# A change to a kernel

A Trainium2 kernel in raw Bass for eight cores. Each change is traced through the code before it is run; then its result is given, and at the end why.

## The inputs

From the reference program:

~~~python
D_MODEL = 1024
BATCH = 8
SEQ = 2048
DEPTH = 1
A_WIDTH = D_MODEL // 2
A_GROUPS = 8
A_GROUP_DIM = A_WIDTH // A_GROUPS
CHUNK = 128
B_WIDTH = D_MODEL // 2
HYENA_ORDER = 2
SHORT_CONV = 3
FILTER_EMB = 33
FILTER_HIDDEN = 64
N_DIRS = 2
DECAY_TARGET = 1e-2
FAST_DECAY_PCT = 0.3
SLOW_DECAY_PCT = 1.5
DECAY_SHIFT = 0.05
N_BRANCHES = 2
D_FF = 4 * D_MODEL
EPS = 1e-6
IN_COLS = 2 * A_WIDTH + (HYENA_ORDER + 1) * B_WIDTH + N_BRANCHES * D_MODEL
def setup_inputs(seed: int = 0) -> dict:
    key = jax.random.key(seed)
    ks = jax.random.split(key, 32)
    nrm = lambda k, s, sc: jax.random.normal(k, s, jnp.float32) * sc
    gain = lambda k, s: 1.0 + 0.02 * jax.random.normal(k, s, jnp.float32)
    Dp = DEPTH
    return {
        "x": nrm(ks[0], (BATCH, SEQ, D_MODEL), 1.0),
        "g_pre_mix": gain(ks[1], (Dp, D_MODEL)),
        "w_in": nrm(ks[2], (Dp, D_MODEL, IN_COLS), D_MODEL ** -0.5),
        "a_v_gain": gain(ks[3], (Dp, A_WIDTH)),
        "a_w_s": nrm(ks[4], (Dp, A_GROUPS, CHUNK, CHUNK), CHUNK ** -0.5),
        "a_b_s": gain(ks[5], (Dp, A_GROUPS, CHUNK)),
        "w_out_a": nrm(ks[6], (Dp, A_WIDTH, D_MODEL), A_WIDTH ** -0.5),
        "b_conv_w": nrm(ks[7], (Dp, SHORT_CONV, (HYENA_ORDER + 1) * B_WIDTH), SHORT_CONV ** -0.5),
        "b_conv_b": nrm(ks[8], (Dp, (HYENA_ORDER + 1) * B_WIDTH), 0.02),
        "b_filt_w1": nrm(ks[9], (Dp, FILTER_EMB, FILTER_HIDDEN), FILTER_EMB ** -0.5),
        "b_filt_b1": nrm(ks[10], (Dp, FILTER_HIDDEN), 0.02),
        "b_filt_f1": gain(ks[11], (Dp, FILTER_HIDDEN)),
        "b_filt_w2": nrm(ks[12], (Dp, FILTER_HIDDEN, FILTER_HIDDEN), FILTER_HIDDEN ** -0.5),
        "b_filt_b2": nrm(ks[13], (Dp, FILTER_HIDDEN), 0.02),
        "b_filt_f2": gain(ks[14], (Dp, FILTER_HIDDEN)),
        "b_filt_w3": nrm(ks[15], (Dp, FILTER_HIDDEN, HYENA_ORDER * N_DIRS * B_WIDTH), FILTER_HIDDEN ** -0.5),
        "b_skip": nrm(ks[16], (Dp, HYENA_ORDER, B_WIDTH), 1.0),
        "w_out_b": nrm(ks[17], (Dp, B_WIDTH, D_MODEL), B_WIDTH ** -0.5),
        "w_o": nrm(ks[18], (Dp, D_MODEL, D_MODEL), D_MODEL ** -0.5),
        "g_post_mix": gain(ks[19], (Dp, D_MODEL)),
        "g_pre_ffn": gain(ks[20], (Dp, D_MODEL)),
        "w_ff1": nrm(ks[21], (Dp, D_MODEL, D_FF), D_MODEL ** -0.5),
        "w_ff2": nrm(ks[22], (Dp, D_FF, D_MODEL), D_FF ** -0.5),
        "g_post_ffn": gain(ks[23], (Dp, D_MODEL)),
    }
~~~

## The kernel

This version passes the check below. Parts that the changes do not touch are left out, as marked.

~~~python
import math
from contextlib import ExitStack
import numpy as np
import ml_dtypes
import concourse.bass as bass
import concourse.mybir as mybir
from concourse.bass_utils import run_bass_kernel_spmd
F32 = mybir.dt.float32
BF16 = mybir.dt.bfloat16
AF = mybir.ActivationFunctionType
ALU = mybir.AluOpType
L = 2048
# ... lines 13 to 15 left out
KB = 1024
# ... lines 17 to 20 left out
S_SS1, S_MV, S_BN, S_PW, S_M, S_H, S_F, S_FB1, S_FB2, S_F16 = 0, 32, 64, 76, 80, 96, 112, 128, 129, 130
# ... lines 22 to 36 left out
def build_program():
# ... lines 38 to 57 left out
    sel_d = dt_in("sel", [34, 2, 128], BF16)
    tabS_d = dt_in("tabS", [128, 7, 128], BF16)
    FT_d = dt_in("FT", [128, 32, 256], BF16)
# ... lines 61 to 73 left out
    with ExitStack() as es:
        ARENA = 204 * KB
        AR = es.enter_context(nc.sbuf_tensor("arena", [128, ARENA // 2], BF16))
        PS = es.enter_context(nc.psum_tensor("ps", [128, 8, 512], F32))
# ... lines 78 to 80 left out
        stats = es.enter_context(nc.sbuf_tensor("stats", [128, 136], F32))
# ... lines 82 to 86 left out
        def view(off, shape, dtype):
            esz = 4 if dtype == F32 else 2
            n = math.prod(shape[1:])
            assert off % 4 == 0 and off + n * esz <= ARENA
            ap = AR[0:shape[0], off // 2: off // 2 + n * esz // 2]
            if dtype != BF16:
                ap = ap.bitcast(dtype)
            if len(shape) == 3:
                ap = ap.rearrange("p (a b) -> p a b", a=shape[1])
            elif len(shape) == 4:
                ap = ap.rearrange("p (a b c) -> p a b c", a=shape[1], b=shape[2])
            return ap
# ... lines 99 to 101 left out
        def sem(name):
            return es.enter_context(nc.semaphore(name))
        def sems(name, n):
            return [sem("%s%d" % (name, b)) for b in range(n)]
        psb = lambda b: PS[:, b, :]
        pspair = lambda s: PS[:, 2 * s:2 * s + 2, :].rearrange("p a b -> p (a b)")
        psp = lambda b: PS[:, b:b + 2, :].rearrange("p a b -> p (a b)")
        psT = lambda b, k: PS[:, b, :].bitcast(BF16)[:, 0:k * 128].rearrange("p (k t) -> p k t", k=k)
        stc = lambda c: stats[:, c:c + 1]
        cpc = lambda c: colp[:, c:c + 1]
        xnT = view(0, [128, 8, L], BF16)
        FT = view(32 * KB, [128, 32, 256], BF16)
# ... lines 114 to 134 left out
        fb = [stats[:, S_FB1:S_FB1 + 1], stats[:, S_FB2:S_FB2 + 1]]
        fc = [colp[:, C_F1:C_F1 + 1], stats[:, S_F16:S_F16 + 1]]
        hr = ring(48, 4, [128, 2, 2 * 512], BF16)
        sqr = ring(160, 2, [128, 1024], BF16)
        fE = ring(84, 2, [128, 512], F32)
        fsum = [view(o * KB, [128, 512], F32) for o in (196, 200)]
        stA = ring(180, 3, [128, 1024], BF16)
        skipRow, sdRow, skP = ring(164, 3, [2, 512], F32)
        skipHL = view(198 * KB, [34, 512], BF16)
        sel = view(202 * KB, [34, 2, 128], BF16)
        HY_COL = [2048, 1024, 1536]
        hwb = [view(o * KB, [128, 8, 512], BF16) for o in (112, 120, 112)]
        hpc = ring(128, 3, [128, 1024], F32)
        hob = ring(140, 2, [128, L], BF16)
        z_tok = view(96 * KB, [128, NT, 512], BF16)
        x1_tok = view(80 * KB, [128, NT, 512], BF16)
        x2_tok = view(96 * KB, [128, NT, 512], BF16)
        HY_DST = [z_tok, x1_tok, x2_tok]
        Az = ring(148, 4, [128, 2, 512], BF16)
        Ak = ring(156, 4, [128, 2, 512], BF16)
        KS = ring(164, 2, [128, 2, 512], F32)
        Pr = ring(172, 2, [128, 2, 512], BF16)
# ... lines 157 to 162 stand in the diff
        bsel = view(203 * KB, [104, 512], BF16)
        y_aT = view(112 * KB, [128, 4, L], BF16)
        wbU = view(64 * KB, [128, 8, 512], BF16)
        wbV = view(72 * KB, [128, 8, 512], BF16)
        guv = ring(128, 3, [128, 1024], F32)
        wsT = view(200 * KB, [128, 8, 128], BF16)
        vnb = ring(140, 4, [128, 512], BF16)
        ya = ring(144, 3, [128, 512], BF16)
        mergedT = view(148 * KB, [128, 8, L], BF16)
        woa, wob = ring(80, 2, [128, 4, D], BF16)
        wg = ring(180, 2, [128, 8, 2, 128], BF16)
        sga = ring(64, 2, [128, 512], F32)
        sgb = ring(68, 2, [128, 512], F32)
        m1 = ring(72, 2, [128, 512], F32)
        m2 = ring(76, 2, [128, 512], F32)
        wo = view(128 * KB, [128, 8, D], BF16)
        GpmRow = view(144 * KB, [128, D], F32)
        rowP2 = view(188 * KB, [128, 2048], F32)
        GpreRow, GpfRow = rowP2[:, 0:1024], rowP2[:, 1024:2048]
        wff2 = view(0, [128, 32, D], BF16)
        fT = view(64 * KB, [128, 32, 512], BF16)
        w1b = [view(o * KB, [128, 8, 256], BF16) for o in (196, 200, 184)]
        hnT = mergedT
        tmp = ring(112, 4, [128, D], F32)
        hsb = ring(180, 2, [128, D], BF16)
        hv = [view((96 + 4 * i if i < 4 else 4 * i - 16) * KB, [128, D], F32) for i in range(NT)]
        consts, small_ld, norm_ld, filt_ld = sem("consts"), sem("small_ld"), sem("norm_ld"), sem("filt_ld")
        skip_ld, tab_ld, w3_ld = map(sem, ("skip_ld", "tab_ld", "w3_ld"))
        xt_ld = sems("xt_ld", 8)
        s1_sq, s1_xs, s1_tr, s1_cp = map(sem, ("s1_sq", "s1_xs", "s1_tr", "s1_cp"))
        n_sd, n_rs = sem("n_sd"), sem("n_rs")
        f_wa, f_wm, f_wp, f_p1, f_p2, f_a, f_sin, f_e, f_q, f_hs = map(
            sem, ("f_wa", "f_wm", "f_wp", "f_p1", "f_p2", "f_a", "f_sin", "f_e", "f_q", "f_hs"))
        f_hp, f_E, f_h, f_sq, f_ss, f_nm, f_A, f_Ae, f_sd, f_nr, f_sk, f_nc, f_cs = map(
            sem, ("f_hp", "f_E", "f_h", "f_sq", "f_ss", "f_nm", "f_A", "f_Ae", "f_sd", "f_nr", "f_sk", "f_nc", "f_cs"))
        stA_st = sems("stA_st", 3)
        hy_wb = sems("hy_wb", 3)
        hy_ed, hy_ee, hy_p, hy_pc, hy_e, hy_w, hy_o, hy_ob, hy_t, hy_cp = map(
            sem, ("hy_ed", "hy_ee", "hy_p", "hy_pc", "hy_e", "hy_w", "hy_o", "hy_ob", "hy_t", "hy_cp"))
        st_p, st_e = sem("st_p"), sem("st_e")
# ... lines 203 to 212 stand in the diff
            sem, ("g_ya", "g_yb", "g_pa", "g_pb", "g_sa", "g_sb", "g_m1", "g_m2", "g_m"))
        wff1_cv, wff2_cv = sem("wff1_cv"), sem("wff2_cv")
        wff2_ld = sems("wff2_ld", 4)
        w1b_ld = sems("w1b_ld", 3)
        hv_ld = sems("hv_ld", 4)
        m_p, m_sq, p_sd, p_rs, m_tmp, m_h, h_sq, h_sd, h_rs, h_sb, h_t, h_cp = map(
            sem, ("m_p", "m_sq", "p_sd", "p_rs", "m_tmp", "m_h", "h_sq", "h_sd", "h_rs", "h_sb", "h_t", "h_cp"))
        f1_p, f1_r, f1_f, f2_p, o_tmp, o_w = map(
            sem, ("f1_p", "f1_r", "f1_f", "f2_p", "o_tmp", "o_w"))
        out_st, h_st = sems("out_st", 4), sems("h_st", 6)
        def wait_past(e, s, n):
            if n > 0:
                e.wait_ge(s, n)
        def wait_stores(e, ring_sems, n):
            for b in range(len(ring_sems)):
                wait_past(e, ring_sems[b], 16 * ring_count(n, b, len(ring_sems)))
        def sync_program(sp):
            def store_A(a, dst):
                sp.dma_start(out=dst, in_=stA[a % 3]).then_inc(stA_st[a % 3], 16)
            def load_Ak(o, q):
                m = 16 * o + q
                wait_past(sp, lp_k, 2 * (m - 3))
                sp.dma_start(out=Ak[m % 4], in_=rows_of(Dk[o], q)).then_inc(Ak_ld[m % 4], 16)
# ... lines 236 to 263 left out
            for i in range(NT):
                wait_past(sp, xt_ld[i % 8], 16 * (i // 8))
                sp.dma_start(out=xt[i], in_=x[i * 128:(i + 1) * 128, :]).then_inc(xt_ld[i % 8], 16)
                if i == 3:
# ... lines 268 to 270 left out
                    sp.dma_start(out=sel, in_=sel_d).then_inc(norm_ld, 16)
# ... lines 272 to 316 left out
            sp.wait_ge(a_t, NT)
# ... lines 318 to 374 left out
        def gpsimd_program(pl):
            def projection(g):
                for hf in range(2):
                    c0 = HY_COL[g] + hf * 256
                    pl.dma_start(out=hwb[g][:, :, hf * 256:(hf + 1) * 256], in_=w_in_v[:, :, c0:c0 + 256]
                                 ).then_inc(hy_wb[g], 16)
            def convert_ff1(n0, n1):
                for fp in range(n0, n1):
                    pl.dma_start(out=wff1s_d[fp].rearrange("p (k c) -> p k c", k=8),
                                 in_=w_ff1_v[:, :, fp * 256:(fp + 1) * 256]).then_inc(wff1_cv, 16)
            def load_ff2(c):
                pl.dma_start(out=wff2[:, c * 4:(c + 1) * 4, :], in_=w_ff2_v[:, c * 4:(c + 1) * 4, :]
                             ).then_inc(wff2_ld[c // 2], 16)
            def convert_ff2(c):
                pl.dma_start(out=wff2s_d[c].rearrange("p (k c) -> p k c", k=4),
                             in_=w_ff2_v[:, c * 4:(c + 1) * 4, :]).then_inc(wff2_cv, 16)
            def load_wg(j):
                for ab in range(2):
                    c0 = 2560 + ab * 1024 + j * 128
                    pl.dma_start(out=wg[j % 2][:, :, ab, :], in_=w_in_v[:, :, c0:c0 + 128]).then_inc(wg_ld[j % 2], 16)
            def gate_root(j):
# ... lines 396 to 403 stand in the diff
            for o in range(2):
                pl.memset(fsum[o], 0.0).then_inc(f_ss, 1)
            for w in range(32):
                pl.wait_ge(f_sq, w + 1)
                for d in range(2):
                    pl.wait_ge(f_ss, 2 * w + d + 2 if w or d else 2)
                    pl.tensor_tensor(out=fsum[w % 2], in0=fsum[w % 2], in1=sqr[w % 2][:, d * 512:(d + 1) * 512], op=ALU.add
                                     ).then_inc(f_ss, 1)
                if w == 9:
                    pl.wait_ge(s1_xs, 4)
                    projection(0)
                if w == 11:
                    projection(1)
                if w == 14:
                    pl.wait_ge(s1_xs, 8)
                    pl.dma_start(out=FT, in_=FT_d).then_inc(tab_ld, 16)
                if w >= 17 and w % 3 == 2:
                    convert_ff1(w // 3 - 5, w // 3 - 4)
            pl.wait_ge(f_nm, 1)
            pl.dma_start(out=wsT, in_=wsT_d).then_inc(gate_ld, 16)
            pl.wait_ge(f_A, 32)
            pl.wait_ge(f_sq, 32)
            pl.dma_start(out=IT, in_=IT_d).then_inc(tab_ld, 16)
            pl.wait_ge(hy_p, 8)
            projection(2)
            pl.wait_ge(st_p, 4)
            pl.wait_ge(s1_xs, NT)
            pl.dma_start(out=wbU, in_=w_in_v[:, :, 0:512]).then_inc(gate_ld, 16)
            pl.wait_ge(st_p, 8)
            convert_ff1(5, 6)
            pl.wait_ge(st_p, 14)
            convert_ff1(6, 7)
            pl.wait_ge(lp_b, 2)
            pl.dma_start(out=wbV, in_=w_in_v[:, :, 512:1024]).then_inc(gate_ld, 16)
            for n in range(3):
                pl.wait_ge(lp_b, 10 + 8 * n)
                convert_ff1(7 + n, 8 + n)
# ... lines 441 to 447 stand in the diff
            pl.dma_start(out=woa, in_=w_out_a.rearrange("(k p) c -> p k c", p=128)).then_inc(wout_ld, 16)
            gate_root(2)
            pl.wait_ge(lp_b, 40)
            convert_ff1(12, 13)
            gate_root(3)
            pl.wait_ge(lp_b, 46)
            pl.dma_start(out=wob, in_=w_out_b.rearrange("(k p) c -> p k c", p=128)).then_inc(wout_ld, 16)
            wait_stores(pl, stA_st, 64)
            gate_root(4)
            pl.wait_ge(lp_b, 52)
            convert_ff1(13, 14)
            pl.wait_ge(lp_b, 58)
            load_wg(0)
            convert_ff1(14, 15)
            for j in range(5, 8):
                gate_root(j)
            pl.wait_ge(iv_p, 29)
            load_wg(1)
            pl.wait_ge(a_y, NT)
            pl.wait_ge(a_vnb, NT)
# ... lines 468 to 478 left out
        def tensor_program(pe):
# ... lines 480 to 485 left out
            def hidden_layer(layer, g):
                for t in range(2):
# ... lines 488 to 491 left out
                    else:
                        pe.wait_ge(f_q, ch + 1)
                        pe.matmul(psb(2 * ch + 1), fw2, fs1[ch], start=True, stop=True).then_inc(f_p2, 1)
            def hidden_layers():
                pe.wait_ge(small_ld, 80)
                pe.wait_ge(consts, 6)
                for k in range(4):
                    hidden_layer(k // 2, k % 2)
            def filter_products(w):
# ... lines 501 to 504 left out
                for d in range(2):
                    wc = slice(o * 1024 + d * 512, o * 1024 + d * 512 + 512)
                    wait_past(pe, f_h, 2 * (w - 1) + d + 1 if w else 0)
                    pe.matmul(psb(d), HM[:, cols], WH[:, wc], start=True, stop=False)
                    pe.matmul(psb(d), HM[:, cols], WM[:, wc], start=False, stop=False)
                    pe.matmul(psb(d), HL[:, cols], WL[:, wc], start=False, stop=True).then_inc(f_hp, 1)
# ... lines 511 to 515 left out
            def filter_step_one(a):
# ... lines 517 to 522 left out
                pe.matmul(psb(2), tabS[:, T_C, :], hf, start=True, stop=False)
                pe.matmul(psb(2), tabS[:, c2, :], hb, start=False, stop=True)
                pe.matmul(psb(3), tabS[:, T_SN, :], hf, start=True, stop=False)
                pe.matmul(psb(3), tabS[:, s2, :], hb, start=False, stop=True).then_inc(f_A, 1)
# ... lines 527 to 532 left out
            def step_one(k, rhs):
                wait_past(pe, st_e, k)
                pe.matmul(psb(2), tabS[:, T_C, :], rhs, start=True, stop=True)
                pe.matmul(psb(3), tabS[:, T_SN, :], rhs, start=True, stop=True).then_inc(st_p, 1)
# ... lines 537 to 586 left out
                        hy_edges(0)
                    if w == 35:
                        filter_norm()
                    if w in T_AT:
                        hy_trans(T_AT.index(w))
                norm_columns()
            def second_projection():
                hy_half(8, 0)
                hy_half(8, 1)
                hy_trans(6)
                hy_trans(7)
                hy_edges(1)
                for u in range(9, 18):
                    for half in range(2):
                        k = 2 * (u - 9) + half
                        hy_half(u, half)
                        if k < 16:
                            step_one(k, z_tok[:, k, :])
                    if u >= 10:
# ... lines 606 to 617 stand in the diff
                pe.matmul(psb(2 + n % 2), FT[:, g, 64:192], Az[m % 4][:, ab, :], start=True, stop=True).then_inc(lp_z, 1)
            def loop_inverse(o, g):
                n = 32 * o + g
                pe.wait_ge(lp_m, n + 1)
                if o == 0:
                    wait_past(pe, lp_ea, g)
                elif g >= 1:
                    if g % 2 == 1:
                        pe.wait_ge(lp_ea, 32 + (g - 1) // 2 + 1)
                    else:
                        pe.wait_ge(lp_eb, (g - 1) // 2 + 1)
                pe.matmul(psb(4), IT[:, g, 0, :], Pr[n % 2][:, 0, :], start=True, stop=False)
                pe.matmul(psb(4), IT[:, g, 1, :], Pr[n % 2][:, 1, :], start=False, stop=True).then_inc(lp_b, 1)
            def first_loop_and_third_projection():
                pe.wait_ge(tab_ld, 32)
# ... lines 633 to 638 stand in the diff
                    if g < 32:
                        loop_products(0, g)
                    if g < 24 and g % 4 < 2:
                        hy_half(18 + g // 4, g % 4)
                    if g % 8 in (0, 2) and g < 32:
                        hy_trans(16 + 2 * (g // 8) + g % 8 // 2)
            def inverse_step_two(m):
                pe.wait_ge(Bld_ld[m % 4], 16 * (m // 4 + 1))
                wait_past(pe, iv_w, m - 1)
                pe.matmul(psb(m % 2), tabS[:, 5, :], Bld[m % 4][:, 0, :], start=True, stop=False)
                pe.matmul(psb(m % 2), tabS[:, 6, :], Bld[m % 4][:, 1, :], start=False, stop=True).then_inc(iv_p, 1)
            def gate_in(i, part):
                if i == 0 and part == 0:
                    pe.wait_ge(gate_ld, 48)
                    pe.wait_ge(hy_cp, 24)
                if part == 0:
                    wait_past(pe, a_gv, i)
                for k in range(4 * part, 4 * part + 4):
                    pe.matmul(psb(5), xnT[:, k, i * 128:(i + 1) * 128], wbU[:, k, :], start=(k == 0), stop=(k == 7))
                    m = pe.matmul(psb(6), xnT[:, k, i * 128:(i + 1) * 128], wbV[:, k, :], start=(k == 0), stop=(k == 7))
                if part == 1:
                    m.then_inc(a_p, 1)
            def gate_mix(i):
                pe.wait_ge(a_vnb, i + 1)
                wait_past(pe, a_cp, i)
                if i == 0:
                    pe.wait_ge(f_sk, 13)
                pe.matmul(psb(7), bsP, bsel, start=True, stop=False)
                for g in range(8):
                    m = pe.matmul(PS[:, 7, g * 64:(g + 1) * 64], wsT[:, g, :], vnb[i % 4][:, g * 64:(g + 1) * 64],
                                  start=False, stop=(g == 7))
                m.then_inc(a_sp, 1)
            def gate_trans(i):
                pe.wait_ge(a_y, i + 1)
                for cb in range(4):
                    t = pe.transpose(psT(7, 4)[:, cb, :], ya[i % 3][:, cb * 128:(cb + 1) * 128], ident[:])
                t.then_inc(a_t, 1)
            def gate_slot(t):
                j, s = t // 8, t % 8
                if s in (0, 1, 4, 5) and j < 8:
                    gate_in(2 * j + s // 4, s % 4)
                if s == 2 and 1 <= j < 9:
                    gate_mix(2 * j - 2)
                elif s == 4 and 1 <= j < 9:
                    gate_trans(2 * j - 2)
                elif s == 6 and 1 <= j < 9:
                    gate_mix(2 * j - 1)
                elif s == 0 and 2 <= j:
                    gate_trans(2 * j - 3)
            def first_result():
                pe.wait_ge(lp_ea, 32)
                for t in range(4):
                    gate_slot(t)
                for n2 in range(18):
                    if n2 < 16:
                        inverse_step_two(n2)
                    if n2 >= 2:
                        pe.wait_ge(iv_w, n2 - 1)
                        step_one(16 + n2 - 2, ur[n2 % 2])
                    if n2 < 14:
# ... lines 699 to 704 stand in the diff
                    if g < 32:
                        loop_products(1, g)
                    gate_slot(18 + g)
            def second_result():
                pe.wait_ge(lp_eb, 16)
                for t in range(52, 56):
                    gate_slot(t)
                for n2 in range(18):
                    if n2 < 16:
                        inverse_step_two(16 + n2)
                    gate_slot(56 + n2)
                    if 2 <= n2 < 18:
                        j = n2 - 2
                        pe.wait_ge(iv_w, 16 + j + 1)
                        wait_past(pe, zo_cp, j // 2 - 1)
                        for cb in range(4):
                            t = pe.transpose(psT(2 + j // 2 % 2, 8)[:, 4 * (j % 2) + cb, :],
                                             ur[j % 2][:, cb * 128:(cb + 1) * 128], ident[:])
                        t.then_inc(zo_t, 1)
            def merge():
                pe.wait_ge(wout_ld, 32)
                pe.wait_ge(a_cp, NT)
                pe.wait_ge(zo_cp, 8)
                for it in range(32):
# ... lines 729 to 731 left out
                    for cb in range(4):
                        m = pe.matmul(psb(b0), woa[:, cb, j * 128:(j + 1) * 128], y_aT[:, cb, t0:t0 + 512],
                                      start=(cb == 0), stop=(cb == 3))
                    m.then_inc(g_ya, 1)
                    for cb in range(4):
                        m = pe.matmul(psb(b0 + 1), wob[:, cb, j * 128:(j + 1) * 128], zoT[:, cb, t0:t0 + 512],
# ... lines 738 to 741 left out
                    for k in range(8):
                        m = pe.matmul(psb(b0 + 2), wg[j % 2][:, k, 0, :], xnT[:, k, t0:t0 + 512], start=(k == 0),
                                      stop=(k == 7))
                    m.then_inc(g_pa, 1)
                    for k in range(8):
                        m = pe.matmul(psb(b0 + 3), wg[j % 2][:, k, 1, :], xnT[:, k, t0:t0 + 512], start=(k == 0),
                                      stop=(k == 7))
                    m.then_inc(g_pb, 1)
            def merged_out(i):
# ... lines 751 to 754 left out
                for half in range(2):
                    for k in range(8):
                        m = pe.matmul(psb(2 * out_pair(i) + half), mergedT[:, k, i * 128:(i + 1) * 128],
# ... lines 758 to 765 left out
            def ff1_unit(tb, f):
# ... lines 767 to 775 left out
                for k in range(8):
                    m = pe.matmul(psb(ff1_bank(tb, f)), w1b[n % 3][:, k, (f % 2) * 128:(f % 2) * 128 + 128],
                                  hnT[:, k, tb * 512:(tb + 1) * 512], start=(k == 0), stop=(k == 7))
                m.then_inc(f1_p, 1)
            def ff2(i):
# ... lines 781 to 784 left out
                for half in range(2):
                    for f in range(32):
# ... lines 787 to 790 left out
                        m = pe.matmul(psb(2 * s + half), fT[:, f, q * 128:(q + 1) * 128],
# ... lines 792 to 815 left out
        def scalar_program(ac):
# ... lines 817 to 832 left out
            def filter_weights():
                ac.wait_ge(f_wp, 1)
                ac.copy(out=WM, in_=w3).then_inc(f_wm, 1)
# ... lines 836 to 839 left out
            def x_root(b):
                ac.wait_ge(s1_sq, 8 * b + 8)
                eight = stats[:, S_SS1 + 8 * b:S_SS1 + 8 * b + 8]
# ... lines 843 to 856 left out
            def filter_evict(a):
                ac.wait_ge(f_A, a + 1)
                wait_past(ac, stA_st[a % 3], 16 * (a // 3))
                ac.copy(out=stA[a % 3], in_=psp(2)).then_inc(f_Ae, 1)
            def step_one(k):
# ... lines 862 to 864 left out
                ac.copy(out=stA[a % 3], in_=psp(2)).then_inc(st_e, 1)
            def hy_edges(g):
                ac.wait_ge(hy_ed, g + 1)
                wait_past(ac, hy_ob, 8 * g - 8)
                ac.copy(out=edgeS[:, g % 2, :], in_=PS[:, 7, 0:8]).then_inc(hy_ee, 1)
            def hy_unit(u):
# ... lines 871 to 875 left out
                act(hpc[u % 3], psp(hy_bank(u)), AF.Identity, w1c, cbc).then_inc(hy_pc, 1)
            def hy_copy(n):
                g, cb, half = n // 8, n % 8 // 2, n % 2
                ac.wait_ge(hy_t, n + 1)
                ac.copy(out=HY_DST[g][:, half * 8:(half + 1) * 8, cb * 128:(cb + 1) * 128], in_=psT(7, 8)
# ... lines 881 to 903 left out
                    if w - 1 in T_AT:
                        hy_copy(T_AT.index(w - 1))
            def second_projection():
                hy_copy(6)
                hy_copy(7)
                hy_edges(1)
                ac.wait_ge(f_cs, 8)
                hy_unit(8)
                for u in range(9, 18):
                    if u < 17:
                        step_one(2 * u - 18)
                    hy_unit(u)
                    if u < 17:
                        step_one(2 * u - 17)
                    if u >= 10:
                        hy_copy(u - 2)
                    if u == 16:
                        hy_edges(2)
            def loop_evict_k(o, g):
# ... lines 923 to 929 stand in the diff
                ac.wait_ge(lp_b, n + 1)
                wait_past(ac, Bst_st[m % 4], 16 * (m // 4))
                ac.copy(out=Bst[m % 4][:, n % 2, :], in_=psb(4)).then_inc(lp_ea, 1)
            def first_loop_and_third_projection():
                for g in range(34):
                    if g >= 2:
                        loop_evict_b(0, g - 2)
                    if g < 32:
                        loop_evict_k(0, g)
                    if g < 24 and g % 4 == 2:
                        hy_unit(18 + g // 4)
                    if g % 8 in (1, 3) and g < 32:
                        hy_copy(16 + 2 * (g // 8) + g % 8 // 2)
            def gate_in(i):
                ac.wait_ge(a_p, i + 1)
                wait_past(ac, a_y, i - 2)
                act(guv[i % 3], psp(5), AF.Gelu_apprx_tanh).then_inc(a_gv, 1)
            def gate_copy(i):
                ac.wait_ge(a_t, i + 1)
                ac.copy(out=y_aT[:, :, i * 128:(i + 1) * 128], in_=psT(7, 4)).then_inc(a_cp, 1)
# ... lines 950 to 972 left out
            def second_result():
# ... lines 974 to 976 left out
                for n2 in range(20):
                    gate_slot(56 + n2)
                    if 4 <= n2 < 20 and n2 % 2 == 0:
                        j = (n2 - 4) // 2
                        ac.wait_ge(zo_t, 2 * j + 2)
                        ac.copy(out=zoT4[:, :, :, 2 * j:2 * j + 2],
                                in_=psT(2 + j % 2, 8).rearrange("p (r c) n -> p c n r", r=2)).then_inc(zo_cp, 1)
            def merge():
                for it in range(32):
# ... lines 986 to 988 left out
                    act(sga[bb], psb(b0 + 2), AF.Sigmoid).then_inc(g_sa, 1)
                    ac.wait_ge(g_pb, it + 1)
                    wait_past(ac, g_m2, it - 1)
                    act(sgb[bb], psb(b0 + 3), AF.Sigmoid).then_inc(g_sb, 1)
# ... lines 993 to 1005 left out
            def hn_copy(i):
                ac.wait_ge(h_t, i + 1)
                ac.copy(out=hnT[:, :, i * 128:(i + 1) * 128], in_=psT(6 + i % 2, 8)).then_inc(h_cp, 1)
            def ff1_unit(tb, f):
                n, bank = 32 * tb + f, psb(ff1_bank(tb, f))
# ... lines 1011 to 1023 left out
            ac.wait_ge(consts, 6)
# ... lines 1025 to 1048 left out
        def vector_program(ve):
            def tt(o, a, b, op):
                return ve.tensor_tensor(out=o, in0=a, in1=b, op=op)
            def stt(o, a, s, b, op0, op1):
                return ve.scalar_tensor_tensor(out=o, in0=a, scalar=s, in1=b, op0=op0, op1=op1)
            def ts(o, a, s1, s2, op0, op1):
                if s2 is None:
                    return ve.tensor_scalar(out=o, in0=a, scalar1=s1, scalar2=None, op0=op0)
                return ve.tensor_scalar(out=o, in0=a, scalar1=s1, scalar2=s2, op0=op0, op1=op1)
            def inverse_root(col, had, s):
                ve.wait_ge(*had)
                ve.reciprocal(out=col, in_=col).then_inc(s, 1)
            def biases():
                ve.wait_ge(small_ld, 80)
                ts(fc[1], cpc(C_F2), 16.0, None, ALU.mult, None).then_inc(consts, 1)
                for j in range(2):
                    tt(fb[j], cpc((C_F1, C_F2)[j]), cpc((C_B1, C_B2)[j]), ALU.mult).then_inc(consts, 1)
            def hidden_in(layer, g):
                rows = slice(0, 64 if layer == 0 else 128)
                for t in range(2):
# ... lines 1069 to 1075 stand in the diff
            def hidden_out(layer, g):
                rows = slice(0, 64 if layer == 0 else 128)
                for t in range(2):
                    ch = 2 * g + t
                    n = 4 * layer + ch
                    a, e, q = fa[ch][rows, :], fe[ch][rows, :], fq[ch][rows, :]
                    ve.wait_ge(f_sin, 4 * n + 4)
                    stt(e, e, 0.5, q, ALU.subtract, ALU.mult).then_inc(f_e, 1)
                    ve.wait_ge(f_e, n + 1)
                    dst = fs1[ch] if layer == 0 else h2T[:, ch * 512:(ch + 1) * 512]
                    stt(dst, a, 0.5, e, ALU.subtract, ALU.mult).then_inc(f_q, 1)
            def filter_weights(part):
                if part == 0:
                    ve.wait_ge(w3_ld, 32)
                    ve.wait_ge(f_wa, 48)
                    tt(w3, w3, WH, ALU.subtract).then_inc(f_wp, 1)
                else:
                    ve.wait_ge(f_wm, 1)
                    tt(WL[0:64, :], w3[0:64, :], WM[0:64, :], ALU.subtract).then_inc(f_wp, 1)
            def hidden_split(g, part):
# ... lines 1096 to 1102 left out
                elif part == 2:
                    ve.wait_ge(f_hs, 5 * g + 1)
                    tt(rH[64:128, :], h2T[64:128, c], HL[64:128, c], ALU.subtract).then_inc(f_hs, 1)
# ... lines 1106 to 1108 left out
                else:
                    ve.wait_ge(f_hs, 5 * g + 4)
                    tt(HL[64:128, c], rH[64:128, :], HM[64:128, c], ALU.subtract).then_inc(f_hs, 1)
# ... lines 1112 to 1125 left out
            def x_scale(i):
                if i % 8 == 0:
                    eight = stats[:, S_SS1 + i:S_SS1 + i + 8]
# ... lines 1129 to 1135 left out
            def filter_scale(w):
# ... lines 1137 to 1141 left out
                for d in range(2):
                    ve.wait_ge(f_hp, 2 * w + d + 1)
                    stt(hr[s % 4][:, o, d * 512:(d + 1) * 512], fE[s % 2], 0.8, psb(d), ALU.add, ALU.mult
                        ).then_inc(f_h, 1)
            def norm_rows():
                ve.memset(skipHL, 0.0).then_inc(f_sk, 1)
                ve.wait_ge(f_sd, 1)
                ve.wait_ge(skip_ld, 16)
                tt(skP, skipRow, sdRow, ALU.mult).then_inc(f_nr, 1)
                ve.wait_ge(f_nr, 2)
                ve.wait_ge(f_sk, 1)
                ve.tensor_copy(out=skipHL[0:2, :], in_=skP).then_inc(f_sk, 1)
                ve.wait_ge(f_sk, 2)
                tt(skipHL[32:34, :], skP, skipHL[0:2, :], ALU.subtract).then_inc(f_sk, 1)
            def gate_bias():
                ve.memset(bsP, 0.0).then_inc(f_sk, 1)
                ve.wait_ge(filt_ld, 96)
                ve.wait_ge(f_sk, 4)
                n = 4
                for part, r in enumerate((0, 64, 96)):
                    rows = slice(r, r + 8)
                    for k in range(part + 1):
                        ve.tensor_copy(out=bsP[rows, :], in_=bsF[rows, :]).then_inc(f_sk, 1)
                        n += 1
                        if k < part:
                            ve.wait_ge(f_sk, n)
                            tt(bsF[rows, :], bsF[rows, :], bsP[rows, :], ALU.subtract).then_inc(f_sk, 1)
                            n += 1
                            ve.wait_ge(f_sk, n)
            def norm_columns():
# ... lines 1172 to 1174 left out
                for o in range(2):
                    for j, c in enumerate((C_W0, C_W1, C_W2, C_CB)):
                        tt(csc[:, o, j, :], colp[:, c + 4 * o:c + 4 * o + 4], nrc[:, o:8:2], ALU.mult
                           ).then_inc(f_cs, 1)
            def hy_unit(u, part=None):
# ... lines 1180 to 1183 left out
                p, pc = psp(hy_bank(u)), hpc[u % 3]
                ob = hob[(u // 2) % 2][:, half * 1024:(half + 1) * 1024]
                if part != 1:
                    ve.wait_ge(hy_pc, u + 1)
                    ve.wait_ge(hy_ee, g + 1)
                    if half == 1:
                        stt(pc[:, 0:1], edge[:, 0:1], w0c, pc[:, 0:1], ALU.mult, ALU.add).then_inc(hy_e, 1)
                    stt(pc[:, 1:1024], p[:, 0:1023], w0c, pc[:, 1:1024], ALU.mult, ALU.add).then_inc(hy_w, 1)
# ... lines 1192 to 1197 left out
                stt(ob[:, 0:1023], p[:, 1:1024], w2c, pc[:, 0:1023], ALU.mult, ALU.add).then_inc(hy_o, 1)
                if half == 0:
                    stt(ob[:, 1023:1024], edge[:, 1:2], w2c, pc[:, 1023:1024], ALU.mult, ALU.add).then_inc(hy_ob, 1)
                else:
                    ve.tensor_copy(out=ob[:, 1023:1024], in_=pc[:, 1023:1024]).then_inc(hy_ob, 1)
            def filters_and_first_projection():
                ve.wait_ge(norm_ld, 48)
                for w in range(STEPS):
                    if w < 32:
                        filter_scale(w)
                    if 1 <= w < 6:
                        hidden_split(1, w - 1)
                    if w in X_AT:
                        x_scale(X_AT.index(w))
                    if w - 2 in X_AT:
                        x_copy(X_AT.index(w - 2))
                    if w - 2 in U_AT:
                        hy_unit(U_AT.index(w - 2))
                norm_columns()
            def second_projection():
                ve.wait_ge(f_cs, 8)
                for u in range(8, 18):
                    hy_unit(u)
                    if u == 12:
# ... lines 1222 to 1229 stand in the diff
                z = PS[:, 2 + n % 2:3 + n % 2, :].broadcast_to([128, 2, 512])
                tt(Pr[n % 2], z, KS[n % 2], ALU.mult).then_inc(lp_m, 1)
            def loop_evict_b(o, g):
                n = 32 * o + g
                m = n // 2
                ve.wait_ge(lp_b, n + 1)
# ... lines 1236 to 1241 stand in the diff
                    if g < 24 and g % 4 >= 2:
                        hy_unit(18 + g // 4, g % 4 - 2)
            def gate_stats(i):
                bn = stats[:, S_BN + 6 * (i % 2):S_BN + 6 * (i % 2) + 6]
                ve.wait_ge(a_gv, i + 1)
                wait_past(ve, a_var, i - 1)
                ve.bn_stats(out=bn, in_=guv[i % 3][:, 512:1024]).then_inc(a_bn, 1)
                ve.wait_ge(a_bn, i + 1)
                ve.bn_aggr(out=stats[:, S_MV + 2 * i:S_MV + 2 * i + 2], in_=bn).then_inc(a_var, 1)
                if i % 2 == 1:
                    two = stats[:, S_MV + 2 * i - 1:S_MV + 2 * i + 2:2]
                    ve.wait_ge(a_var, i + 1)
                    ts(two, two, EPS, None, ALU.add, None).then_inc(n_sd, 1)
            def gate_in(i):
                v = guv[i % 3][:, 512:1024]
                ve.wait_ge(n_rs, i // 2 + 3)
                ts(v, v, stc(S_MV + 2 * i), stc(S_MV + 2 * i + 1), ALU.subtract, ALU.mult).then_inc(a_vn, 1)
                ve.wait_ge(a_vn, i + 1)
                wait_past(ve, a_sp, i - 3)
                tt(vnb[i % 4], v, gainRow, ALU.mult).then_inc(a_vnb, 1)
            def gate_out(i):
                ve.wait_ge(a_sp, i + 1)
                wait_past(ve, a_t, i - 2)
                tt(ya[i % 3], psb(7), guv[i % 3][:, 0:512], ALU.mult).then_inc(a_y, 1)
            def gate_slot(t):
                j, s = t // 8, t % 8
                if s in (3, 7) and j < 8:
                    gate_stats(2 * j + s // 4)
                if s == 0 and 1 <= j < 9:
                    gate_in(2 * j - 2)
                elif s == 1 and 1 <= j < 9:
                    gate_in(2 * j - 1)
                elif s in (3, 7) and 1 <= j < 9:
                    gate_out(2 * j - 2 + s // 4)
            def first_result():
                ve.wait_ge(hy_cp, 24)
                ve.wait_ge(skip_ld, 32)
                for t in range(4):
                    gate_slot(t)
                for n2 in range(16):
                    if n2 < 16:
                        ve.wait_ge(iv_p, n2 + 1)
                        wait_past(ve, st_p, 16 + n2 - 1 if n2 >= 2 else 0)
                        stt(ur[n2 % 2], psb(n2 % 2), 1.0 / 2048.0, x1_tok[:, n2, :], ALU.mult, ALU.mult).then_inc(iv_w, 1)
# ... lines 1286 to 1291 stand in the diff
                    if g < 32:
                        loop_product(1, g)
                    gate_slot(18 + g)
            def second_result():
                ve.wait_ge(st_p, 32)
                for t in range(52, 56):
                    gate_slot(t)
                for n2 in range(17):
                    if n2 < 16:
                        ve.wait_ge(iv_p, 16 + n2 + 1)
                        wait_past(ve, zo_t, n2 - 1)
                        stt(ur[n2 % 2], psb(n2 % 2), 1.0 / 2048.0, x2_tok[:, n2, :], ALU.mult, ALU.mult).then_inc(iv_w, 1)
                    gate_slot(56 + n2)
            def merge():
                for it in range(32):
                    j, tg, b0, bb = it // 4, it % 4, 4 * (it % 2), it % 2
                    ve.wait_ge(g_ya, it + 1)
                    ve.wait_ge(g_sa, it + 1)
                    wait_past(ve, g_m, it - 1)
                    tt(m1[bb], psb(b0), sga[bb], ALU.mult).then_inc(g_m1, 1)
                    ve.wait_ge(g_yb, it + 1)
                    ve.wait_ge(g_sb, it + 1)
                    tt(m2[bb], psb(b0 + 1), sgb[bb], ALU.mult).then_inc(g_m2, 1)
                    ve.wait_ge(g_m1, it + 1)
                    ve.wait_ge(g_m2, it + 1)
                    tt(mergedT[:, j, tg * 512:(tg + 1) * 512], m1[bb], m2[bb], ALU.add).then_inc(g_m, 1)
            def merged_norm(i):
# ... lines 1319 to 1329 left out
                tt(hv[i], hv[i], tmp[i % 4], ALU.add).then_inc(m_h, 1)
            def hn_norm(i):
                inverse_root(stc(S_H + i), (h_sd, i + 1), h_rs)
                ve.wait_ge(h_rs, i + 1)
                ve.wait_ge(m_h, i + 1)
                wait_past(ve, h_t, i - 1)
                stt(hsb[i % 2], hv[i], stc(S_H + i), GpreRow, ALU.mult, ALU.mult).then_inc(h_sb, 1)
            def ff2(i):
                inverse_root(stc(S_F + i), (p_sd, NT + i + 1), p_rs)
                ve.wait_ge(p_rs, NT + i + 1)
                ve.wait_ge(m_h, NT)
                wait_past(ve, out_st[i % 4], 16 * (i // 4))
                stt(tmp[i % 4], pspair(i % 2), stc(S_F + i), GpfRow, ALU.mult, ALU.mult).then_inc(o_tmp, 1)
                ve.wait_ge(o_tmp, i + 1)
                ve.wait_ge(hv_ld[i % 4], 16 * (2 + i // 4))
                tt(tmp[i % 4], tmp[i % 4], hv[i % 4], ALU.add).then_inc(o_w, 1)
            ve.memset(stats[:], 0.0).then_inc(consts, 1)
            ve.memset(epsT[:, 0:1], EPS).then_inc(consts, 1)
            ve.memset(epsT[:, 1:2], math.log(16.0)).then_inc(consts, 1)
            ve.memset(sel2[:], 0.0).then_inc(consts, 1)
# ... lines 1350 to 1356 stand in the diff
            first_loop_and_third_projection()
            first_result()
            second_loop()
            second_result()
            merge()
            for i in range(NT + 1):
                if i < NT:
                    merged_norm(i)
                if i >= 1:
                    hn_norm(i - 1)
            for i in range(NT):
                ff2(i)
        with nc.Block() as block:
            @block.sync
            def _(sp):
                sync_program(sp)
            @block.gpsimd
            def _(pl):
                gpsimd_program(pl)
# ... lines 1376 to 1386 left out
def _constants():
# ... lines 1388 to 1397 left out
    FT = np.zeros((4, 16, 2, 32, 4, 4, 16))
    IT = np.zeros((2, 4, 16, 32, 2, 4, 16, 2))
    for l in range(4):
        cl, sl = c[:, l].transpose(1, 0, 2), s[:, l].transpose(1, 0, 2)
        for half in range(2):
            FT[l, :, 0, :, half, l, :], FT[l, :, 1, :, half, l, :] = cl, sl
            FT[l, :, 0, :, 2 + half, l, :], FT[l, :, 1, :, 2 + half, l, :] = -sl, cl
# ... lines 1405 to 1409 left out
    _CONST["FT"] = np.ascontiguousarray(FT.reshape(128, 32, 256)).astype(bf)
    _CONST["IT"] = np.ascontiguousarray(IT.reshape(128, 32, 2, 128)).astype(bf)
    _CONST["ident"] = np.eye(128, dtype=np.float32).astype(bf)
    _CONST["sel"] = np.zeros((34, 2, 128), np.float32).astype(bf)
    for o in range(2):
        _CONST["sel"][[o, 32 + o], o, :] = 1.0
# ... lines 1416 to 1432 left out
def kernel(x, g_pre_mix, w_in, a_v_gain, a_w_s, a_b_s, w_out_a, b_conv_w, b_conv_b,
# ... lines 1434 to 1459 left out
    shared = {
# ... lines 1461 to 1465 left out
        "ident": c["ident"], "sel": c["sel"], "tabS": c["tabS"], "FT": c["FT"], "IT": c["IT"],
# ... lines 1467 to 1478 left out
~~~

## The check

Each version is built for the chip and then run in the instruction-level simulator with its race detector on. The run must end, and the outputs must be finite and agree with the reference within bounds. A version can fail by a data race, a semaphore race, a deadlock, NaN or inf, wrong values, a read of memory that it has not written, or a refusal by the build. The simulator fills memory that was never written with NaN and refuses most reads of bytes that still belong to an earlier tile.

## Change 1, to the kernel above

~~~diff
--- before.py
+++ after.py
@@ -157,6 +157,7 @@
         Bst = [view(o * KB, [128, 2, 512], BF16) for o in (176, 178, 190, 192)]
         Bld = ring(186, 4, [128, 2, 512], BF16)
         ur = ring(194, 2, [128, 512], BF16)
+        skB = view(194 * KB, [128, 512], F32)
         zoT = view(32 * KB, [128, 4, L], BF16)
         bsF = view(170 * KB, [104, 128], F32)
         bsP = view(202 * KB + 512, [104, 128], BF16)
@@ -203,10 +204,11 @@
         Az_ld, Ak_ld, Bst_st, Bld_ld = sems("Az_ld", 4), sems("Ak_ld", 4), sems("Bst_st", 4), sems("Bld_ld", 4)
         lp_k, lp_z, lp_ke, lp_m, lp_b = map(sem, ("lp_k", "lp_z", "lp_ke", "lp_m", "lp_b"))
         lp_ea, lp_eb = sem("lp_ea"), sem("lp_eb")
+        lp_kr = sem("lp_kr")
         iv_p, iv_w, zo_t, zo_cp = map(sem, ("iv_p", "iv_w", "zo_t", "zo_cp"))
         gate_ld = sem("gate_ld")
-        a_p, a_pw, a_gv, a_bn, a_var, a_vn, a_vnb, a_sp, a_y, a_t, a_cp = map(
-            sem, ("a_p", "a_pw", "a_gv", "a_bn", "a_var", "a_vn", "a_vnb", "a_sp", "a_y", "a_t", "a_cp"))
+        a_p, a_gv, a_bn, a_var, a_vn, a_vnb, a_sp, a_y, a_t, a_cp = map(
+            sem, ("a_p", "a_gv", "a_bn", "a_var", "a_vn", "a_vnb", "a_sp", "a_y", "a_t", "a_cp"))
         wout_ld, wo_ld, gains_ld = map(sem, ("wout_ld", "wo_ld", "gains_ld"))
         wg_ld = sems("wg_ld", 2)
         g_ya, g_yb, g_pa, g_pb, g_sa, g_sb, g_m1, g_m2, g_m = map(
@@ -396,8 +398,6 @@
                 two = stats[:, S_MV + 4 * j + 1:S_MV + 4 * j + 4:2]
                 pl.wait_ge(n_sd, j + 3)
                 pl.tensor_tensor(out=two, in0=two, in1=stats[:, S_PW:S_PW + 2], op=ALU.pow).then_inc(n_rs, 1)
-            pl.wait_ge(consts, 1)
-            pl.memset(stats[:, S_PW:S_PW + 2], -0.5).then_inc(a_pw, 1)
             pl.wait_ge(small_ld, 80)
             for w, lo in ((WH, 0), (WH, 64), (WL, 64)):
                 pl.dma_start(out=w[lo:lo + 64, :], in_=fw3_d).then_inc(f_wa, 16)
@@ -441,7 +441,7 @@
             for n in range(2):
                 pl.wait_ge(iv_w, 2 + 8 * n)
                 convert_ff1(10 + n, 11 + n)
-                pl.wait_ge(a_pw, 1)
+                pl.wait_ge(consts, 7)
                 gate_root(n)
             pl.wait_ge(iv_w, 16)
             pl.wait_ge(lp_b, 34)
@@ -606,12 +606,14 @@
                         hy_trans(u - 2)
                     if u == 16:
                         hy_edges(2)
+            def spread_skip(o):
+                pe.matmul(psb(4), sel[:, o, :], skipHL, start=True, stop=True).then_inc(f_sk, 1)
             def loop_products(o, g):
                 n, m, ab = 32 * o + g, 16 * o + g // 2, g % 2
                 pe.wait_ge(Ak_ld[m % 4], 16 * (m // 4 + 1))
+                wait_past(pe, lp_kr, n + o + 1)
+                pe.matmul(psb(0), FT[:, g, 0:128], Ak[m % 4][:, ab, :], start=True, stop=True)
                 wait_past(pe, lp_ke, n)
-                pe.matmul(psb(0), FT[:, g, 0:128], Ak[m % 4][:, ab, :], start=True, stop=False)
-                pe.matmul(psb(0), sel[:, o, :], skipHL, start=False, stop=True)
                 pe.matmul(psb(1), FT[:, g, 128:256], Ak[m % 4][:, ab, :], start=True, stop=True).then_inc(lp_k, 1)
                 pe.wait_ge(Az_ld[m % 4], 16 * (m // 4 + 1))
                 wait_past(pe, lp_m, n - 1)
@@ -633,6 +635,7 @@
                 pe.wait_ge(f_sk, 3)
                 pe.wait_ge(hy_ob, 18)
                 pe.wait_ge(st_e, 16)
+                spread_skip(0)
                 for g in range(34):
                     if g >= 2:
                         loop_inverse(0, g - 2)
@@ -699,6 +702,7 @@
                         gate_slot(4 + n2)
             def second_loop():
                 pe.wait_ge(st_e, 32)
+                spread_skip(1)
                 for g in range(34):
                     if g >= 2:
                         loop_inverse(1, g - 2)
@@ -923,7 +927,7 @@
                 n = 32 * o + g
                 ac.wait_ge(lp_k, n + 1)
                 wait_past(ac, lp_m, n - 1)
-                ac.copy(out=KS[n % 2].rearrange("p a b -> p (a b)"), in_=psp(0)).then_inc(lp_ke, 1)
+                ac.copy(out=KS[n % 2][:, 1, :], in_=psb(1)).then_inc(lp_ke, 1)
             def loop_evict_b(o, g):
                 n = 32 * o + g
                 m = n // 2
@@ -1069,7 +1073,7 @@
                     ch = 2 * g + t
                     n = 4 * layer + ch
                     ve.wait_ge((f_p1, f_p2)[layer], ch + 1)
-                    ve.wait_ge(consts, 9)
+                    ve.wait_ge(consts, 10)
                     wait_past(ve, f_q, n - 3)
                     ts(fa[ch][rows, :], PS[rows, 2 * ch + layer, :], fc[layer][rows, :], fb[layer][rows, :],
                        ALU.mult, ALU.add).then_inc(f_a, 1)
@@ -1222,8 +1226,16 @@
                         norm_rows()
                     if u == 14:
                         gate_bias()
+            def copy_skip(o):
+                ve.wait_ge(f_sk, o + 4)
+                ve.tensor_copy(out=skB, in_=psb(4)).then_inc(lp_kr, 1)
+                ve.wait_ge(lp_kr, 33 * o + 1)
             def loop_product(o, g):
                 n = 32 * o + g
+                ve.wait_ge(lp_k, n + 1)
+                wait_past(ve, lp_m, n - 1)
+                tt(KS[n % 2][:, 0, :], psb(0), skB, ALU.add).then_inc(lp_kr, 1)
+                ve.wait_ge(lp_kr, n + o + 2)
                 ve.wait_ge(lp_ke, n + 1)
                 ve.wait_ge(lp_z, n + 1)
                 wait_past(ve, lp_b, n - 1)
@@ -1236,6 +1248,7 @@
                 wait_past(ve, Bst_st[m % 4], 16 * (m // 4))
                 ve.tensor_copy(out=Bst[m % 4][:, 1, :], in_=psb(4)).then_inc(lp_eb, 1)
             def first_loop_and_third_projection():
+                copy_skip(0)
                 for g in range(32):
                     if g < 32:
                         loop_product(0, g)
@@ -1286,6 +1299,7 @@
                     if n2 < 14:
                         gate_slot(4 + n2)
             def second_loop():
+                copy_skip(1)
                 for g in range(34):
                     if g >= 2 and g % 2 == 1:
                         loop_evict_b(1, g - 2)
@@ -1350,7 +1364,8 @@
             ve.wait_ge(consts, 4)
             ve.memset(sel2[:, 0, 0:1], 1.0).then_inc(consts, 1)
             ve.memset(sel2[:, 1, 1:2], 1.0).then_inc(consts, 1)
-            ve.wait_ge(consts, 6)
+            ve.memset(stats[:, S_PW:S_PW + 2], -0.5).then_inc(consts, 1)
+            ve.wait_ge(consts, 7)
             hidden_layers()
             filters_and_first_projection()
             second_projection()
~~~

### Trace

1. The hunks, in order.
   - Views: `skB` is a new F32 [128, 512] view at 194 KB, 2 KiB per partition, over both `ur` slots.
   - Semaphores: `lp_kr` is added and `a_pw` dropped.
   - GpSimd: the memset of `stats[:, S_PW:S_PW+2]` and its `consts` wait go. The wait before `gate_root(n)` becomes `consts` 7.
   - PE: new `spread_skip(o)` writes bank 4 and increments `f_sk`. `loop_products` loses the `sel` matmul into bank 0 and gains a wait on `lp_kr`. `spread_skip` is called at the head of each loop.
   - ScalarE: `loop_evict_k` copies only bank 1 to `KS[...][:, 1, :]`.
   - VectorE: the `hidden_in` wait goes from `consts` 9 to 10. New `copy_skip(o)` reads bank 4 and writes `skB`. `loop_product` adds bank 0 and `skB` into `KS[...][:, 0, :]`. The `S_PW` memset arrives, with a wait on `consts` 7.

2. `consts` count. The memsets of `stats`, two `epsT` columns and `sel2` give 4; the two `sel2` ones give 6; `S_PW` gives 7; `biases` adds 3, so 10. `hidden_in` waits for 10, which agrees. The VectorE queue is strict FIFO, so value 6, on which PE and ScalarE wait, still stands for the second `sel2` one. The `S_PW` memset comes after `ve.wait_ge(consts, 4)`, so the whole-`stats` memset is complete before it. GpSimd's pow in `gate_root` reads `S_PW` after `pl.wait_ge(consts, 7)`. The dropped `a_pw` has no remaining printed use. Closed by these counts.

3. `lp_kr` count. `copy_skip(0)` gives 1. In `loop_product(0, g)` the add gives n + 2, and the next wait is `n + o + 2`: n = 0 gives 2, n = 15 gives 17, n = 31 gives 33. `copy_skip(1)` gives 34 and waits for `33 * 1 + 1` = 34. At n = 32, o = 1 the add gives 35 and the wait asks 35; at n = 63 both are 66. On PE, `wait_past(pe, lp_kr, n + o + 1)` asks 1 at n = 0, 2 at n = 1, 34 at n = 32, 66 - 1 = 65 at n = 63. Each is the value left by the previous add (or the copy), so bank 0 is read before it is overwritten. All waits are met by one producer, VectorE.

4. Split eviction of banks 0 and 1. `lp_k` is incremented by the bank 1 matmul, issued after the bank 0 matmul; the Trainium skill's TensorE page says MATMULs complete in program order, so `lp_k` covers both. Bank 1 is rewritten only after `wait_past(pe, lp_ke, n)`. Does the KS slot get overwritten early? Both writers wait for `lp_m` n - 1, the product that read slot n % 2 two trips before. The product waits for `lp_kr` n + o + 2 and `lp_ke` n + 1, so both halves are present. The add has one PSUM input and one SBUF input, which is legal on VectorE. No cycle shows at n = 0: PE needs `lp_kr` 1, which needs only `copy_skip(0)`.

5. `spread_skip` operands. `sel[:, o, :]` is [34, 128] and `skipHL` is [34, 512], both BF16, from partition 0; the output is one full bank with `start=True`. `sel` and `skipHL` are filled as for the removed matmul: PE waits `f_sk` 3 before the first loop. Legal.

6. `f_sk` count, since `spread_skip` reuses it and `copy_skip` waits `o + 4`. In `norm_rows`: memset of `skipHL` gives 1, the copy 2, the subtraction 3. The question is whether 4 then means the first `spread_skip`. `gate_bias` also increments `f_sk`: the memset of `bsP` gives 4. Part 0 copies once: 5. Part 1 copies, subtracts, copies: 6, 7, 8. Part 2 copies, subtracts, copies, subtracts, copies: 9 to 13. This agrees with `pe.wait_ge(f_sk, 13)` in `gate_mix`. So `spread_skip(0)` takes `f_sk` from 13 to 14 and `spread_skip(1)` to 15.

7. The order of those events. `gate_bias` runs in `second_projection` of VectorE at `u == 14`, before `hy_unit(15)` to `hy_unit(17)`. PE waits `hy_ob` 18 before `spread_skip(0)`, so `gate_bias` is wholly done and `f_sk` stands at 13 when that matmul is issued. The VectorE program goes from `second_projection()` straight to `first_loop_and_third_projection()`, whose first line is `copy_skip(0)`. There `ve.wait_ge(f_sk, 0 + 4)` is already met by VectorE's own `bsP` memset.

8. Does something else order `ve.tensor_copy(out=skB, in_=psb(4))` after the bank 4 matmul? The chain runs the other way: VectorE's `hy_ob` 18 releases PE, then PE writes bank 4, while VectorE goes on to the copy with nothing further to wait for. `lp_kr` 1 releases `loop_products(0, 0)` but not `spread_skip(0)`. No wait in the other direction exists either: PE does not wait for the copy before `spread_skip(0)`. The matmul's write and the VectorE read of bank 4, all partitions, are therefore unordered. The PSUM page of the Trainium skill names a TensorE write with a VectorE read on one bank × quadrant as a collision if simultaneous, and tells kernels to guard by semaphore.

9. What the copy would see if it ran first: bank 4 with whatever an earlier stage left. Which banks `hy_bank` gives is in lines left out, so old data versus never-written data is undecided; the values would not be the spread skip row in any case.

10. Second loop. `copy_skip(1)` waits `f_sk` 5, met long before. `spread_skip(1)` sits behind `pe.wait_ge(st_e, 32)`. VectorE arrives after its last `iv_w` 16 work in `first_result` and its gate slots; its printed waits on `st_p` reach only `16 + n2 - 1` = 30 at n2 = 15. So the copy out of bank 4 is again unordered with that matmul. `skB` also overlies both `ur` slots, and PE's `step_one` reads of `ur` for n2 = 16 and 17 (st_p 31 and 32) are not waited for before `skB` is written. That is a second unordered pair. A wait for 15 would have covered it through `st_e` 32.

11. Bank 4 afterwards. `loop_inverse(0, 0)` writes bank 4 after `lp_m` 1, and that product follows `copy_skip(0)` on VectorE; that later overwrite is ordered. `gate_mix`'s wait for 13 is unaffected, as the PE increments come after 13 is reached. As to a semaphore race on `f_sk`: the VectorE increments 1 to 13 all precede PE's through `hy_ob` 18, and the waits for 4 and 5 are met deterministically by VectorE's own increments. The semaphore's order is sound; only the threshold names the wrong event.

12. Weighing. The first fault met on every schedule is at `copy_skip(0)`: wait value 4 where the spread matmul is the 14th increment, leaving the VectorE read of PSUM bank 4 unordered with the PE write. The race around `skB`/`ur` and the second copy come later. Wrong or NaN values would follow, but the detector should speak first: a data race on PSUM bank 4 is forecast. A semaphore-race report or a hang is less likely, since every printed count is reached and `f_sk`'s increments are ordered.

Verdict before the run: it fails with a data race (chance of passing: 3 in 100).

### Result

The version failed with a data race.

~~~text
PsumBankConflict: PSUM bank conflict (core 0): PE WRITE(ps) and the earlier DVE READ(ps) both use PSUM bank 4, partitions 0-31, and nothing orders them: the earlier instruction is DVE instruction #231 and engine PE is only synchronized with DVE instructions through #230.
Prior Instruction I-10228 : DVE TensorCopy out=[dt.float32@arena_set+49664:[[52224, 128], [1, 512]]] in=[dt.float32@ps_set+2048:[[4096, 128], [1, 512]]]  update:S[lp_kr]++1
Current Instruction I-2292 :  PE Matmult out=[dt.float32@ps_set+2048:[[4096, 128], [1, 512]]] in=[dt.bfloat16@arena_set+101376:[[104448, 34], [1, 512]], dt.bfloat16@arena_set+103424:[[104448, 34], [1, 128]]] start_tensor_calc=True stop_tensor_calc=True tile_size=(64, 128) tile_position=(0, 0)  update:S[f_sk]++1
~~~

## Trying a fix

Steps 6 to 8 and 10 found this: DVE #231, the bank 4 TensorCopy incrementing `lp_kr`, passes `f_sk` 4, while PE's conflicting Matmult supplies count 14. `copy_skip` must wait for 14 and 15; the latter also closes the `skB`/`ur` pair.

~~~diff
--- before.py
+++ after.py
@@ -1228,5 +1228,5 @@
                         gate_bias()
             def copy_skip(o):
-                ve.wait_ge(f_sk, o + 4)
+                ve.wait_ge(f_sk, o + 14)
                 ve.tensor_copy(out=skB, in_=psb(4)).then_inc(lp_kr, 1)
                 ve.wait_ge(lp_kr, 33 * o + 1)
~~~

Counts 14 and 15 are exactly the two `spread_skip` matmuls, so each copy follows its write. The second also follows PE's last `ur` reads. No cycle shows: PE's `hy_ob` 18 and `st_e` 32 need nothing later from VectorE. The remaining risk is an earlier user of the 194 KB bytes or bank 4 in left-out lines; waiting on PE likely orders those too. Chance of passing: 91 in 100.

The patched version passed the check.

The run confirms that the patched version passes the check, not run on a chip. The patch cures both orderings: the bank 4 copies and the rewrite of `ur` as `skB`. It gives up only VectorE's running ahead of `spread_skip`, whose row the adds need anyway. The forecast's remark on earlier users of bank 4 and the 194 KB bytes guesses at left-out lines. A semaphore of its own for `spread_skip` would also do.

## Why change 1 failed

The rule comes from the code and the message: a wait orders a read after a write only if it cannot be met without the producer's own increment or another one that is ordered after the write. Before the change the skip matmul accumulated into bank 0 on PE, and its reader, ScalarE's copy, waited for `lp_k`, which a later matmul in the same queue raised.

A run of the failing version on a chip would be at risk too: the copy could take old bank contents, and the PSUM page says a TensorE write meeting a VectorE read on one bank and quadrant raises a hardware error and corrupts the read (not run).

The trace in hindsight. Steps 6 to 8 decided it, and they hold: the recount of `f_sk`, the wait that VectorE meets itself, and the missing edge on bank 4.

Step 9 rightly left the old contents of bank 4 open, because the bank use lies in lines left out; the result does not settle that. Step 10's second pair, `skB` written over `ur` while PE may still read it, was not reached by the failing run. The patched version orders it, as step 10 had said a wait for 15 would.

To carry over. When a new producer increments a semaphore that already counts other work, add up every earlier increment on it, those in other helpers included, and check that the consumer's wait cannot be met without the new producer's increment or one ordered after its write.
